# A change to a kernel

A Trainium2 kernel in raw Bass. Each change is traced through the code before it is run; then its result is given, and at the end why.

## The inputs

From the reference program:

~~~python
D_MODEL = 1024
BATCH = 1
SEQ = 128
DEPTH = 1
DEC_BATCH = 1
DEC_SEQ = 512
PAST_LEN = 256
GRID_W = 64
N_HEADS = 8
KV_HEADS = 2
Q_PER_KV = N_HEADS // KV_HEADS
HEAD_DIM = 64
ATTN_WIDTH = N_HEADS * HEAD_DIM
KV_WIDTH = KV_HEADS * HEAD_DIM
Q_BLOCK = 128
ROPE_THETA = 10000.0
ROPE_PAIRS = HEAD_DIM // 4
R_HEADS = 8
R_HEAD_DIM = 64
R_WIDTH = R_HEADS * R_HEAD_DIM
DECAY_RANK = 64
ICLR_RANK = 64
GATE_RANK = 128
R_IN_WIDTH = 3 * R_WIDTH + DECAY_RANK + ICLR_RANK + GATE_RANK
IN_WIDTH = ATTN_WIDTH + 2 * KV_WIDTH + R_IN_WIDTH + 2 * D_MODEL
D_FF = 2816
N_MOD = 6
NORM_EPS = 1e-6
GN_EPS = 64e-5
DECAY_OFFSET = 0.5
kernel_name = "hybrid_dit_attn_rwkv7_prefix_step"
~~~

The reference program's inputs, by name, type and shape:

~~~text
x_prompt: float32 [1, 128, 1024]
x_sample: float32 [1, 512, 1024]
cache_k: float32 [1, 1, 2, 256, 64]
cache_v: float32 [1, 1, 2, 256, 64]
state_rwkv: float32 [1, 1, 2, 8, 64, 64]
c: float32 [1, 1024]
c_ctx: float32 [1024]
w_ada: float32 [1, 1024, 6144]
b_ada: float32 [1, 6144]
norm1_g: float32 [1, 1024]
w_in: float32 [1, 1024, 4608]
q_norm_g: float32 [1, 64]
k_norm_g: float32 [1, 64]
rwkv_conv: float32 [1, 3, 1792]
rwkv_w0: float32 [1, 2, 512]
rwkv_w2: float32 [1, 2, 64, 512]
rwkv_a0: float32 [1, 2, 512]
rwkv_a2: float32 [1, 2, 64, 512]
rwkv_g2: float32 [1, 128, 512]
rwkv_k_k: float32 [1, 512]
rwkv_k_a: float32 [1, 512]
rwkv_r_k: float32 [1, 8, 64]
rwkv_ln_g: float32 [1, 512]
rwkv_ln_b: float32 [1, 512]
w_attn_br: float32 [1, 512, 1024]
w_rwkv_br: float32 [1, 512, 1024]
w_out: float32 [1, 1024, 1024]
norm2_g: float32 [1, 1024]
ffn_up: float32 [1, 1024, 5632]
ffn_conv: float32 [1, 3, 5632]
ffn_down: float32 [1, 2816, 1024]
final_norm_g: float32 [1024]
~~~

## The kernel

This version passes the check below. Parts that the changes do not touch are left out, as marked.

~~~python
from contextlib import ExitStack
import numpy as np
import concourse.bass as bass
from concourse import mybir
ALU = mybir.AluOpType
ACT = mybir.ActivationFunctionType
F32 = mybir.dt.float32
F32R = mybir.dt.float32r
AX = mybir.AxisListType.X
ds = bass.ds
P = 128
D = 1024
KD = D // P
T = 640
LAT, CTX = 512, 128
TP = 644
L0, C0 = 1, 514
HALF = TP // 2
FLAT = 512 - HALF
NT = T // P
NU = 14
FF = 22
NBLK_U, NBLK_Q, NBLK_G = 7, 3, 8
BLK_BR = NBLK_U + NBLK_Q + NBLK_G
BLK_OUT = BLK_BR + 4
BLK_UP = BLK_OUT + 4
NBLK = BLK_UP + FF
WEL = KD * 256
LEVELS = (2, 4, 8, 16, 32, 64)
# ... lines 30 to 35 stand in the diff
                    ("rconv", NU * 3), ("fconv", 2 * FF * 3), ("w0", 8), ("a0", 8), ("kk", 4), ("ka", 4),
                    ("rk", 4), ("lng", 4), ("lnb", 4)):
        at[name] = n
        n += w
    return at, n
def const_columns():
    at, n = {}, 0
    for name, w in (("ident", P), ("ones", P), ("blk", P), ("rot", P), ("sii", P), ("mar", 4 * P),
                    ("m1t", 2 * P), ("lev", len(LEVELS) * 2 * P), ("reset", T), ("cos", LAT), ("sin", LAT)):
        at[name] = n
        n += w
    return at, n
def constants():
    at, n = const_columns()
# ... lines 50 to 70 left out
    lev = []
# ... lines 72 to 87 left out
        self.eng, self.sem, self.base, self.n = eng, sem, 0, 0
# ... lines 89 to 94 left out
    def last(self, ins):
        self.need(self.do(ins))
    def enter(self, i, per):
        self.before, self.per = self.n + 0, per
# ... lines 99 to 103 left out
def build(nc, io):
# ... lines 105 to 107 left out
    par_d, con_d, x_d, wada_d, wblk_d, wdn_d = (io[k] for k in ("par", "con", "x", "wada", "wblk", "wdn"))
# ... lines 109 to 112 left out
    br_s = nc.dram_tensor("branch_scratch", [8, P, TP], F32, kind="Internal").ap()
    ctx = ExitStack()
    ctx.enter_context(nc.allow_non_contiguous_dma(reason="small layouts"))
    spot = [16512]
    top = 229344
    def sb(name, shape, dt=F32):
        n = 4 * int(np.prod(shape[1:]))
        t = nc.alloc_sbuf_tensor_at(name, shape, dt, offset=spot[0])
        spot[0] += (n + 31) // 32 * 32
        assert spot[0] <= top, (name, spot[0])
        return t
    def sem(name):
        return ctx.enter_context(nc.semaphore(name))
    ps = ctx.enter_context(nc.psum_tensor("ps", [P, 8, 512], F32))
    psf = ps[:, :, :].rearrange("p b n -> p (b n)")
    def bank(b, n=512, off=0):
        return psf[:, b * 512 + off:b * 512 + off + n]
    par = sb("par", [P, npar])
    con = sb("con", [P, ncon])
    onesr = sb("onesr", [P, P], F32R)
    modT = sb("modT", [P, 48, 2])
    sc1g = sb("sc1g", [P, KD, 2])
    sc2g = sb("sc2g", [P, KD, 2])
    g1h = sb("g1h", [P, KD, 2])
    g2h = sb("g2h", [P, KD, 2])
    silu_c = sb("silu_c", [P, KD, 2])
# ... lines 139 to 142 left out
    raw = [sb(f"raw{s}", [P, WEL]) for s in range(2)]
# ... lines 144 to 150 left out
    hf = [sb(f"hf{s}", [P, TP]) for s in range(2)]
    rs = sb("rs", [P, TP])
    xr = sqf
    norm_end = spot[0]
    hhi = [sb(f"hhi{k}", [P, TP], F32R) for k in range(KD)]
# ... lines 156 to 162 stand in the diff
    spot[0] = top - 4 * (6 * TP + 2 * T)
    qkv = sb("qkv", [P, 6, TP])
    keep_u = spot[0]
    wdad = sb("wdad", [P, T])
    gdT = sb("gdT", [P, T])
    spot[0] = h_end
# ... lines 169 to 173 left out
    spot[0] = common
# ... lines 175 to 180 left out
    arn = [sb(f"arn{s}", [P, TP]) for s in range(2)]
    rt1 = sb("rt1", [P, LAT])
# ... lines 183 to 188 stand in the diff
    prc = sb("prc", [P, 2, 4, P])
    ptc = sb("ptc", [P, 2, 4, P])
    aT = sb("aT", [P, 4, TP])
    assert spot[0] <= top - 4 * (6 * TP + 2 * T)
    spot[0] = common
# ... lines 194 to 203 left out
    after_kt, spot[0] = spot[0], kt_at
    rwo = [sb(f"rwo{s}", [P, TP]) for s in range(2)]
    spot[0] = after_kt
    ksum = [sb(f"ksum{s}", [P, T]) for s in range(2)]
    ecin = [sb(f"ecin{s}", [P, 3, 2, NT]) for s in range(2)]
    ecol = [sb(f"ecol{s}", [P, 3, 2, NT]) for s in range(2)]
# ... lines 210 to 215 stand in the diff
        abm.append(sb(f"abm{s}", [P, 2, 2, 2, P]))
        tm.append(sb(f"tm{s}", [P, 2, 2, P]))
        rm.append(sb(f"rm{s}", [P, 2, 2, P]))
        hm.append(sb(f"hm{s}", [P, 2, 2, P]))
        xa.append(sb(f"xa{s}", [P, 2, 4, 64]))
        bkt.append(sb(f"bkt{s}", [P, 2, 2, P]))
        slot_end = spot[0]
# ... lines 223 to 228 stand in the diff
    mn = [sb(f"mn{s}", [P, NT, 4, 64]) for s in range(2)]
    assert spot[0] <= keep_u, (spot[0], keep_u)
    spot[0] = temps_at
    tb = [sb(f"tb{j}", [P, T]) for j in range(11)]
    assert spot[0] <= keep_u, (spot[0], keep_u)
# ... lines 234 to 240 stand in the diff
    mhi = [sb(f"mhi{k}", [P, TP], F32R) for k in range(KD)]
    mlo = [sb(f"mlo{k}", [P, TP], F32R) for k in range(KD)]
    spot[0] = norm_end
    x1 = sb("x1", [P, KD, TP])
    x1_end = spot[0]
    h2hi = [sb(f"h2hi{k}", [P, TP], F32R) for k in range(KD)]
    h2lo = [sb(f"h2lo{k}", [P, TP], F32R) for k in range(KD)]
    af = sb("af", [P, FF, TP - 2])
    spot[0] = after_ring
# ... lines 250 to 255 left out
    spot[0] = x1_end
# ... lines 257 to 261 left out
    ident, blk1, rotm, ones = cc("ident"), cc("blk"), cc("rot"), cc("ones")
    sii = cc("sii").rearrange("p (h n) -> p h n", h=2)
    mar = cc("mar", 4 * P).rearrange("p (d a n) -> p d a n", d=2, a=2)
    m1t = cc("m1t", 2 * P).rearrange("p (d n) -> p d n", d=2)
    lev = cc("lev", len(LEVELS) * 2 * P).rearrange("p (l d n) -> p l d n", l=len(LEVELS), d=2)
    reset, cosT, sinT = cc("reset", T), cc("cos", LAT), cc("sin", LAT)
    def pc(name, i=0, n=1):
        return par[:, ds(PC[name] + i, n)]
    def halves(ap, n=TP):
        return ap[:, 0:HALF], ap[:, HALF:n]
    def out_halves(b, n=TP):
        at = b * 512 + FLAT
# ... lines 274 to 278 left out
    par_ld, con_ld, x_ld = sem("par_loaded"), sem("constants_loaded"), sem("x_loaded")
    ada_ld = [sem(f"ada_loaded{s}") for s in range(2)]
    w_ld = [sem(f"weights_loaded{s}") for s in range(2)]
    hi_done, lo_done = sem("weights_hi_split"), sem("weights_lo_split")
# ... lines 283 to 288 stand in the diff
    mod_done, setup_done = sem("mod_ready"), sem("derived_ready")
    dve, act = sem("vector_steps"), sem("scalar_steps")
    barrier = sem("phase_over")
# ... lines 292 to 294 left out
    cache_ld = sem("cache_loaded")
# ... lines 296 to 302 stand in the diff
    rw_ld = [sem(f"rwkv_loaded{s}") for s in range(2)]
# ... lines 304 to 311 left out
    dv_e = [sem(f"epilogue_vector{s}") for s in range(2)]
# ... lines 313 to 319 stand in the diff
    x1_ld = sem("x_again_loaded")
# ... lines 321 to 325 left out
    def phase_over(eng, n):
        eng.drain().then_inc(barrier, 1)
        eng.wait_ge(barrier, 4 * n)
# ... lines 329 to 333 left out
        return (it * NT + t) * len(names) + names.index(name) + 1
# ... lines 335 to 351 stand in the diff
                sp.dma_start(raw[s][:, :], wblk_d[2 * i + s]).then_inc(w_ld[s], 16)
        for s in range(2):
            sp.wait_ge(hi_done, NBLK - 1 + s)
            sp.wait_ge(lo_done, NBLK - 1 + s)
            sp.dma_start(raw[s][:, 0:512], wdn_d[s]).then_inc(wd_ld[s], 16)
        with sp.Fori(1, FF) as i:
            for s in range(2):
                sp.wait_ge(d_hi, 2 * i + s - 1)
                sp.wait_ge(d_lo, 2 * i + s - 1)
                sp.dma_start(raw[s][:, 0:512], wdn_d[2 * i + s]).then_inc(wd_ld[s], 16)
        for k in range(KD):
            sp.wait_ge(yo_done, k + 1)
            sp.dma_start(y_d[k], yout[k % 2][:, :]).then_inc(y_st[k % 2], 16)
        for s in range(2):
            sp.wait_ge(y_st[s], 16 * KD // 2)
    @block.gpsimd
    def _(gp):
# ... lines 369 to 389 left out
        gp.wait_ge(kv_st, 32)
        gp.wait_ge(a_st, 16)
        phase_over(gp, 3)
        for i in range(2):
            for s in range(2):
                for j in range(3):
                    gp.dma_start(uc[s][:, j, :], u_s[2 * i + s + 4 * j]).then_inc(rw_ld[s], 16)
                gp.dma_start(wcur[s][:, :, :], wlow_d[2 * i + s]).then_inc(rw_ld[s], 16)
                gp.dma_start(gcur[s][:, :], g2_d[2 * i + s]).then_inc(rw_ld[s], 16)
                gp.dma_start(stv[s][:, :, :], st_d[2 * i + s]).then_inc(rw_ld[s], 16)
            for s in range(2):
                gp.wait_ge(dv_s, 10 * i + s + 1)
                gp.dma_start(ns_d[2 * i + s], stf[s][:, :, :]).then_inc(ns_st, 16)
            for s in range(2):
                gp.wait_ge(rwo_done, 2 * i + s + 1)
                gp.dma_start(br_s[2 * i + s + 4], rwo[s][:, :]).then_inc(rw_st, 16)
            gp.wait_ge(ns_st, 32 * i + 32)
# ... lines 407 to 415 stand in the diff
            gp.dma_start(gld[f % 2][:, :, :], gate_s[f]).then_inc(gl_ld[f % 2], 16)
        gp.wait_ge(tile_done, 2 * BLK_OUT)
        gp.wait_ge(mf_done, KD)
        gp.wait_ge(m_lo, KD)
        gp.dma_start(x1[:, :, :], x_d).then_inc(x1_ld, 16)
        phase_over(gp, 5)
    @block.tensor
    def _(pe):
        def sum_squares(n):
            outs = out_halves(4)
            for k in range(KD):
                pe.wait_ge(sqs_done, n * KD + k + 1)
                for j, part in enumerate((sqh[k % 2], sql[k % 2])):
                    for o, x in zip(outs, halves(part)):
                        mm = pe.matmul(o, onesr[:, :], x, start=(k == 0 and j == 0), stop=(k == KD - 1 and j == 1))
                mm.then_inc(sq_used, 1)
        def dense_tile(s, j, ks, xh, xl, outs, width, stop=True):
            for n, k in enumerate(ks):
                hi = whi[s][:, k * width + j * P:k * width + j * P + P]
                lo = wlo[s][:, k * width + j * P:k * width + j * P + P]
                first, last = n == 0, n == len(ks) - 1
                for w, x in ((hi, xl[n]), (lo, xh[n]), (hi, xh[n])):
                    for o, v in zip(outs, halves(x)):
                        mm = pe.matmul(o, w, v, start=first, stop=last and w is hi and x is xh[n])
                    first = False
            return mm
        def dense_block(b, s, xh, xl):
            for j in range(2):
                if j == 0:
                    pe.wait_ge(lo_done, b + 1)
# ... lines 446 to 466 stand in the diff
            for s in range(2):
                dense_block(2 * i + s, s, hhi, hlo)
# ... lines 469 to 474 left out
        for j in range(5):
            at = 1024 * (j % 2)
# ... lines 477 to 480 left out
            pe.matmul(psf[:, at + 512:at + TP], blk1, asq[j % 2][:, 512:TP], start=True, stop=True).then_inc(ass_done, 1)
# ... lines 482 to 491 left out
        def scores(n):
            h, qt = n // 4, n % 4
# ... lines 494 to 498 left out
            for part in range(2):
                mm = pe.matmul(bank(2 * (n % 2) + 1, 256), q, kst[:, part, h // 4, 512:768], start=part == 0, stop=part == 1)
            mm.then_inc(s_done, 1)
        scores(0)
        for n in range(32):
            h, qt = n // 4, n % 4
            if n < 31:
                scores(n + 1)
# ... lines 507 to 517 stand in the diff
                for c in range(6):
                    mm = pe.matmul(bank(6 + h % 2)[rows], vt[:, c, 64 * (h // 4):64 * (h // 4) + 64],
                                   pt[h % 2][:, c, :], start=(c == 0), stop=(c == 5))
                mm.then_inc(o_done, 1)
        pe.wait_ge(exp_done, 32)
        for g in range(2):
            for j in range(4):
                h = 4 * g + j
                rows = slice(64 * (h % 2), 64 * (h % 2) + 64)
                mm = pe.matmul(bank(2 * g + j % 2, P, P * (j // 2)), qkv[rows, h // 2, C0:C0 + CTX], k2c[rows, g, :],
                               start=True, stop=True)
            mm.then_inc(s_done, 1)
        for g in range(2):
            pe.wait_ge(prob_done, 33 + g)
            for j in range(4):
                mm = pe.transpose(bank(4 + g, P, P * j), prc[:, g, j, :], ident)
            mm.then_inc(pt_done, 1)
# ... lines 535 to 537 left out
            for j in range(4):
                h = 4 * g + j
                rows = slice(64 * (h % 2), 64 * (h % 2) + 64)
                mm = pe.matmul(bank(6 + g, P, P * (j // 2))[rows], vt[:, 6, 64 * g:64 * g + 64], ptc[:, g, j, :],
                               start=True, stop=True)
            mm.then_inc(o_done, 1)
        phase_over(pe, 3)
        def chunk_stage(it, t, s, name):
# ... lines 546 to 550 left out
                pe.wait_ge(ac_g[s], at_stage(AC_ST, it, tt, n))
# ... lines 552 to 557 stand in the diff
                for n, src in enumerate((kt[s], bt[s])):
                    for d in range(2):
                        for h in range(2):
                            mm = pe.matmul(bank(b + 2 * n + h, 256, 256 * d), src[:, d, tok], ar[s][:, d, t, h, :, :],
                                           start=True, stop=True)
            elif name == "TR":
# ... lines 564 to 569 left out
                for d in range(2):
                    for n, src in enumerate((bt[s], kt[s])):
                        mm = pe.transpose(bank(b + 2, P, P * (2 * d + n)), src[:, d, tok], ident)
# ... lines 573 to 611 left out
            elif name == "MN":
                for d in range(2):
                    for h in range(2):
                        o = bank(b + 2, P, P * (2 * d + h))
                        pe.matmul(o, wu[s][:, d, 2 * h:2 * h + 2, :], bkt[s][:, d, 0, :], start=True, stop=False)
                        mm = pe.matmul(o, vz[s][:, 2 * h:2 * h + 2, :], bkt[s][:, d, 1, :], start=False, stop=True)
            mm.then_inc(pe_g[s], 1)
        pe.wait_ge(low_done, 1)
        with pe.Fori(0, 2) as it:
            for s in range(2):
                pe.wait_ge(rw_ld[s], 96 * it + 96)
                for j in range(5):
                    n = 5 * s + j
                    at = 1024 * (n % 2)
# ... lines 626 to 629 left out
                    else:
                        d, low = (j - 1) // 2, (j - 1) % 2
                        rows = slice(64 * low, 64 * low + 64)
# ... lines 633 to 638 stand in the diff
                        chunk_stage(it, t, s, name)
            for s in range(2):
                pe.wait_ge(ac_g[s], at_stage(AC_ST, it, NT - 1, "MN"))
                pe.wait_ge(dv_g[s], at_stage(DV_ST, it, NT - 1, "QY"))
                for d in range(2):
                    for h in range(2):
                        mm = pe.matmul(bank(4 * s + 3, 64, 64 * d)[64 * h:64 * h + 64], mn[s][:, 4, 2 * d + h, :],
                                       si[s][:, 4, d, h, :], start=True, stop=True)
                mm.then_inc(pe_s, 1)
            for j in range(3):
                for s in range(2):
                    pe.wait_ge(dv_s, 10 * it + 2 + 2 * j + s + 1)
                    for d in range(2):
                        t = j if d == 0 else 3 - j
                        for h in range(2):
                            mm = pe.matmul(bank(4 * s, 64, 64 * d)[64 * h:64 * h + 64], mn[s][:, t, 2 * d + h, :],
# ... lines 655 to 730 left out
    def _(ac):
        st = Steps(ac, act)
        def squares(n, src):
            for k in range(KD):
# ... lines 735 to 739 left out
                    ac.wait_ge(d_evac, k + 1)
# ... lines 741 to 750 stand in the diff
                    ac.wait_ge(h_done, n * KD + k - 1)
                for c, (a, w) in enumerate(((L0, LAT), (C0, CTX))):
# ... lines 753 to 758 stand in the diff
            ac.wait_ge(tile_done, 2 * b - 2)
            ac.wait_ge(w_ld[s], 8 * (b - s) + 16)
            split_hi(b, s)
        ac.wait_ge(par_ld, 16)
# ... lines 763 to 774 stand in the diff
            ac.wait_ge(w_ld[s], 16)
            split_hi(s, s)
        def conv_evac(n, j, wcol, fr, fa, conv_k):
# ... lines 778 to 781 left out
            ac.activation(fa[j][:, :], tile(2 * j), ACT.Identity, scale=wcol).then_inc(tile_evac, 1)
# ... lines 783 to 796 left out
        for b in range(NBLK_U + NBLK_Q, BLK_BR):
            if b + 1 < BLK_BR:
                next_hi(b + 1, (b + 1) % 2)
            for j in range(2):
# ... lines 801 to 804 left out
                ac.activation(gout[j][:, :], tile(2 * j), ACT.Tanh, scale=0.5).then_inc(tile_evac, 1)
        phase_over(ac, 2)
        for j in range(5):
# ... lines 808 to 813 left out
            at = 1024 * (j % 2)
            st.last(ac.activation(arn[j % 2][:, :], psf[:, at:at + TP], ACT.Ln, scale=1.0 / 64, bias=EPS))
            ac.activation(arn[j % 2][:, :], arn[j % 2][:, :], ACT.Exp, scale=-0.5).then_inc(arn_done, 1)
        ac.wait_ge(vt_done, 1)
        ac.activation(vt[:, 0:4, :], bank(6).rearrange("p (t n) -> p t n", t=4), ACT.Copy)
        ac.activation(vt[:, 6, :], bank(7, P), ACT.Copy).then_inc(vt_copied, 1)
        def head_out(h):
# ... lines 821 to 834 stand in the diff
            for j in range(4):
# ... lines 836 to 839 left out
        for g in range(2):
            ac.wait_ge(o_done, 9 + g)
# ... lines 842 to 847 stand in the diff
        with ac.Fori(0, 2) as it:
            for s in range(2):
# ... lines 850 to 853 left out
                ac.activation(tb[0][:, :], uk, ACT.Square, scale=pc("kk", 2 * it + s)).then_inc(ac_prep, 1)
                ac.wait_ge(pe_prep, 10 * it + 5 * s + 1)
                at = 1024 * (5 * s % 2)
                ac.activation(tb[1][:, :], psf[:, at:at + T], ACT.Ln, bias=1e-12).then_inc(prep_read, 1)
                ac.wait_ge(prep_read, 10 * it + 5 * s + 3)
                ac.activation(tb[1][:, :], tb[1][:, :], ACT.Exp, scale=-0.5).then_inc(ac_prep, 1)
                for d in range(2):
                    if d == 1:
                        ac.wait_ge(dv_prep, 10 * it + 5 * s + 3)
                    for j, (dst, bias) in enumerate(((tb[3], hw0), (tb[4], ha0))):
                        n = 1 + 2 * d + j
                        at = 1024 * ((5 * s + n) % 2)
                        ac.wait_ge(pe_prep, 10 * it + 5 * s + n + 1)
                        ac.activation(dst[:, :], psf[:, at:at + T], ACT.Tanh, scale=0.5,
# ... lines 868 to 877 stand in the diff
                        b = 4 * s
                        ac.wait_ge(pe_g[s], at_stage(PE_ST, it, t, name))
                        if name == "TR":
                            src = bank(b + 1, 2 * P).rearrange("p (d h n) -> p d h n", d=2, h=2)
                            for d in range(2):
                                ac.activation(xa[s][:, d, 0:4:3, :], src[:, d], ACT.Copy)
# ... lines 884 to 896 left out
            for s in range(2):
                at = (4 * s + 2) * 512
                ac.wait_ge(pe_e[s], 5 * it + 1)
                ac.activation(ep[s][0][:, :], psf[:, at:at + T], ACT.Copy).then_inc(ac_e[s], 1)
# ... lines 901 to 903 left out
            for s in range(2):
                at = (4 * s + 2) * 512
                ac.wait_ge(pe_e[s], 5 * it + 3)
                ac.activation(ep[s][2][:, :], psf[:, at:at + T], ACT.Ln, scale=1.0 / 64, bias=GN_EPS).then_inc(ln_done, 1)
                ac.wait_ge(ln_done, 2 * it + s + 1)
                ac.activation(ep[s][2][:, :], ep[s][2][:, :], ACT.Exp, scale=-0.5).then_inc(ac_e[s], 1)
# ... lines 910 to 921 stand in the diff
                if b < BLK_UP:
                    next_hi(b, b % 2)
            ac.wait_ge(mf_done, f + 1)
            ac.activation(mhi[f][:, :], m1[f % 2][:, :], ACT.Copy).then_inc(m_hi, 1)
        for b in range(BLK_OUT + 2, BLK_UP):
# ... lines 927 to 935 stand in the diff
            if split:
                next_hi(b + 2, s)
            ac.wait_ge(conv_done, 2 * j0 + NU + 2)
            ac.activation(ftg[:, :], fcg[:, :], ACT.Tanh, scale=0.5).then_inc(tg_done, 1)
        for j0 in range(2):
            up_block(BLK_UP + j0, j0, j0 % 2, j0 == 0, True)
# ... lines 942 to 946 left out
        def down_hi(n, s, k, first):
# ... lines 948 to 951 left out
            ac.activation(dhi[s][:, :], af[:, k, :], ACT.Copy).then_inc(d_hi, 1)
# ... lines 953 to 962 left out
    def _(dv):
        st = Steps(dv, dve)
        TT, STT, TS = dv.tensor_tensor, dv.scalar_tensor_tensor, dv.tensor_scalar
        def split_squares(n):
            for k in range(KD):
# ... lines 968 to 971 left out
                TT(sql[k % 2][:, :], sqf[k % 2][:, :], sqh[k % 2][:, :].bitcast(F32), ALU.subtract).then_inc(sqs_done, 1)
        def modulate(n, src, hi, lo):
            dv.wait_ge(rs_done, n + 1)
            for k in range(KD + 1):
                if k < KD:
                    if k >= 2:
# ... lines 978 to 985 stand in the diff
            TT(wlo[s][:, :], raw[s][:, :], whi[s][:, :].bitcast(F32), ALU.subtract).then_inc(lo_done, 1)
# ... lines 987 to 994 stand in the diff
        st.last(STT(sc, sc, 1.0, cin, ALU.add, ALU.mult))
        TS(sc, sc, 0.5, None, ALU.mult).then_inc(silu_done, 1)
        TS(hw0[:, :, :].rearrange("p k c -> p (k c)"), pc("w0", 0, 8), 0.5, None, ALU.mult)
        TS(ha0[:, :, :].rearrange("p k c -> p (k c)"), pc("a0", 0, 8), 0.5, None, ALU.mult)
        TS(kac[:, 0, :], pc("ka", 0, 4), 0.5, None, ALU.mult)
        TS(kac[:, 1, :], pc("ka", 0, 4), -0.5, 1.0, ALU.mult, ALU.add)
        TS(qg8[:, :], pc("qg"), 0.125, None, ALU.mult)
# ... lines 1002 to 1014 stand in the diff
        next_lo(1, 1)
        def convolve(n, j, taps, fr, fa, outs):
            dv.wait_ge(tile_evac, n + 3)
            st.last(STT(fa[j][:, 1:TP - 1], fr[j][:, 0:TP - 2], taps(0), fa[j][:, 1:TP - 1], ALU.mult, ALU.add))
# ... lines 1019 to 1021 left out
        def u_tile(n, j, dst, wait_stored):
# ... lines 1023 to 1047 left out
        for j in range(5):
# ... lines 1049 to 1071 left out
            else:
# ... lines 1073 to 1082 left out
                ins.then_inc(qst_done, 1)
        def score_max(n):
            dv.wait_ge(s_done, n + 1)
            dv.tensor_reduce(nmax[:, n:n + 1], psf[:, 1024 * (n % 2):1024 * (n % 2) + 768], AX, ALU.max, negate=True)\
                .then_inc(max_done, 1)
        score_max(0)
        for n in range(32):
# ... lines 1090 to 1102 stand in the diff
            for r in range(2):
                ins = dv.tensor_reduce(nmax[:, 32 + 4 * g + r:36 + 4 * g:2], bank(2 * g + r, 2 * P).rearrange("p (h n) -> p h n", h=2),
                                       AX, ALU.max, negate=True)
            ins.then_inc(max_done, 1)
        for g in range(2):
# ... lines 1108 to 1110 left out
            TT(prc[:, g], prc[:, g], r.unsqueeze(2).broadcast_to([P, 4, P]), ALU.mult).then_inc(prob_done, 1)
            dv.wait_ge(pt_done, 33 + g)
# ... lines 1113 to 1127 left out
        def prepare(it, s):
# ... lines 1129 to 1133 left out
            for d in range(2):
# ... lines 1135 to 1160 left out
                STT(bt[s][:, d, :], tb[1][:, :], 0.5, eb[:, :], ALU.mult, ALU.mult).then_inc(dv_prep, 1)
        def chunk_stage(it, t, s, name):
# ... lines 1163 to 1170 left out
            if name in ("AK", "AB"):
                dst, o = (akm, 0) if name == "AK" else (abm, 2)
                for h in range(2):
                    ins = TT(dst[s][:, :, h].rearrange("p d a n -> p d (a n)"), bank(b + o + h).rearrange("p (d n) -> p d n", d=2),
# ... lines 1175 to 1191 stand in the diff
                if l < NL - 1:
                    dv.wait_ge(dv_g[s], at_stage(DV_ST, it, t, "R0" if l == 0 else f"T{l - 1}"))
                    st.last(TT(t1, bank(b + 1), t1, ALU.add))
# ... lines 1195 to 1235 left out
        def epilogue(it):
# ... lines 1237 to 1242 left out
            for s in range(2):
                at = 4 * s * 512
# ... lines 1245 to 1253 left out
                for a, w, c in ((0, LAT, L0), (LAT, CTX, C0)):
                    ins = TT(rwo[s][:, c:c + w], psf[:, at + 1024 + a:at + 1024 + a + w], y[:, a:a + w], ALU.mult)
                ins.then_inc(rwo_done, 1)
        with dv.Fori(0, 2) as it:
# ... lines 1258 to 1263 stand in the diff
                        chunk_stage(it, t, s, name)
# ... lines 1265 to 1276 stand in the diff
        for f in range(KD):
            j = f % 2
            dv.wait_ge(tile_done, 2 * BLK_BR + f + 1)
# ... lines 1280 to 1283 left out
            STT(m2[j][:, :], gld[j][:, 1, :], 1.0, tile(4 * j + 2), ALU.add, ALU.mult).then_inc(tile_evac, 1)
            dv.wait_ge(tile_evac, 2 * BLK_BR + f + 3)
            TT(m1[j][:, :], m1[j][:, :], m2[j][:, :], ALU.add).then_inc(mf_done, 1)
# ... lines 1287 to 1292 left out
        for o in range(KD):
            dv.wait_ge(tile_done, 2 * BLK_OUT + o + 1)
            for c, (a, w) in enumerate(((L0, LAT), (C0, CTX))):
                ins = STT(x1[:, o, a:a + w], tile(2 * (o % 2))[:, a:a + w], g1h[:, o, c:c + 1], x1[:, o, a:a + w],
                          ALU.mult, ALU.add)
            ins.then_inc(tile_evac, 1)
            if o in (1, 3):
                next_lo(BLK_OUT + 2 + o // 2, (o // 2) % 2)
        phase_over(dv, 5)
# ... lines 1302 to 1310 stand in the diff
            if split:
                next_lo(b + 2, s)
            dv.wait_ge(tg_done, j0 + 1)
            st.last(STT(fcg[:, :], ftg[:, :], 1.0, fcg[:, :], ALU.add, ALU.mult))
            TT(af[:, j0, :], fcg[:, :], fcu[:, :], ALU.mult).then_inc(act_done, 1)
# ... lines 1316 to 1385 left out
def program(nc, arrays):
    io = {k: nc.dram_tensor(f"in_{k}", a.shape, F32, kind="ExternalInput").ap() for k, a in arrays.items()}
    io["outs"] = [nc.dram_tensor(f"out_{k}", s, F32, kind="ExternalOutput").ap() for k, s in OUTS]
# ... lines 1389 to 1402 left out
~~~

## The check

Each version is built for the chip and then run in the instruction-level simulator with its race detector on. The run must end, and the outputs must be finite and agree with the reference within bounds. A version can fail by a data race, a semaphore race, a deadlock, NaN or inf, wrong values, a read of memory that it has not written, or a refusal by the build. The simulator fills memory that was never written with NaN and refuses most reads of bytes that still belong to an earlier tile.

## Change 1, to the kernel above

~~~diff
--- before.py
+++ after.py
@@ -30,6 +30,7 @@
 EHALF = float(np.exp(-0.5)) / 2
 EPS, GN_EPS = 1e-6, 64e-5
 STEPS_RWKV = 114
+ADA_EARLY = 4
 def columns():
     at, n = {}, 0
     for name, w in (("c", 16), ("bada", 48), ("g1", 8), ("g2", 8), ("gf", 8), ("qg", 1), ("kg", 1),
@@ -156,7 +157,7 @@
     hlo = [sb(f"hlo{k}", [P, TP], F32R) for k in range(KD)]
     h_end = spot[0]
     xT = sb("xT", [P, KD, TP])
-    modrow = sb("modrow", [2, 6 * D])
+    modrow = sb("modrow", [2, 512 * ADA_EARLY])
     spot[0] = common
     adaw = [sb(f"adaw{s}", [P, KD, 512]) for s in range(2)]
     assert spot[0] <= after_ring
@@ -183,6 +184,7 @@
     rt2 = sb("rt2", [P, LAT])
     pr = [sb(f"pr{s}", [P, 768]) for s in range(2)]
     pt = [sb(f"pt{s}", [P, 6, LAT]) for s in range(2)]
+    rdiag = [sb(f"rdiag{s}", [P, P]) for s in range(2)]
     nmax = sb("nmax", [P, 40])
     lsum = sb("lsum", [P, 40])
     rsum = sb("rsum", [P, 40])
@@ -210,6 +212,7 @@
     si = [sb(f"si{s}", [P, NT, 2, 2, 64]) for s in range(2)]
     vz = [sb(f"vz{s}", [P, 4, 64]) for s in range(2)]
     akm, abm, tm, rm, hm, xa, bkt, ep = [], [], [], [], [], [], [], []
+    chunk_at = spot[0]
     for s in range(2):
         slot_at = spot[0]
         akm.append(sb(f"akm{s}", [P, 2, 2, 2, P]))
@@ -223,6 +226,12 @@
         spot[0] = slot_at
         ep.append([sb(f"ep{s}_{j}", [P, T]) for j in range(4)])
         spot[0] = slot_end
+    chunk_end = spot[0]
+    spot[0] = chunk_at
+    adl = [sb(f"adl{s}", [P, KD, 512]) for s in range(2)]
+    adrow = [sb(f"adrow{s}", [2, 512]) for s in range(2)]
+    assert spot[0] <= chunk_end
+    spot[0] = chunk_end
     wu = [h[:, :, :, :].rearrange("p d h (b n) -> p d (h b) n", b=2) for h in hm]
     temps_at = spot[0]
     qy = [sb(f"qy{s}", [P, NT, 2, 2, P]) for s in range(2)]
@@ -234,7 +243,7 @@
     spot[0] = after_ring
     bhi = [sb(f"bhi{k}", [P, TP], F32R) for k in range(8)]
     blo = [sb(f"blo{k}", [P, TP], F32R) for k in range(8)]
-    bld = [sb(f"bld{s}", [P, TP]) for s in range(2)]
+    bld = [sb(f"bld{s}", [P, TP]) for s in range(8)]
     gld = [sb(f"gld{s}", [P, 2, TP]) for s in range(2)]
     m1 = [sb(f"m1_{s}", [P, TP]) for s in range(2)]
     m2 = [sb(f"m2_{s}", [P, TP]) for s in range(2)]
@@ -283,6 +292,7 @@
     tile_done, tile_evac = sem("product_tile_done"), sem("product_tile_read")
     conv_done = sem("convolved")
     sq_done, sqs_done, sq_used, rs_done = sem("squares_ready"), sem("squares_split"), sem("squares_summed"), sem("rsqrt_ready")
+    hh_done = sem("modulated_hi")
     xr_done, hf_done, h_done = sem("normalized"), sem("modulated"), sem("modulated_split")
     ctanh_done, silu_done = sem("silu_tanh"), sem("silu_ready")
     ada_done, row_done, modt_done = sem("mod_row_product"), sem("mod_row_copied"), sem("mod_turned")
@@ -296,7 +306,7 @@
     asq_done, ass_done, arn_done, aqn_done, arot_done, aq_done = (
         sem("q_squares"), sem("q_square_sums"), sem("q_rsqrt"), sem("q_normed"), sem("q_rotated"), sem("q_roped"))
     vt_done, vt_copied = sem("v_turned"), sem("v_copied")
-    qst_done = sem("qk_parts")
+    qst_done, pt_copied_a = sem("qk_parts"), sem("probs_copied_by_scalar")
     s_done, max_done, exp_done, prob_done, pt_done, pt_copied, o_done, o_copied = (
         sem("scores"), sem("score_max"), sem("exponentials"), sem("probabilities"), sem("probs_turned"),
         sem("probs_copied"), sem("head_out"), sem("head_out_copied"))
@@ -313,7 +323,7 @@
     ac_e = [sem(f"epilogue_scalar{s}") for s in range(2)]
     ln_done = sem("variance_log")
     rwo_done, rw_st, ns_st = sem("rwkv_out"), sem("rwkv_stored"), sem("state_stored")
-    b_ld = [sem(f"branch_loaded{s}") for s in range(2)]
+    b_ld = [sem(f"branch_loaded{s}") for s in range(8)]
     gl_ld = [sem(f"gates_loaded{s}") for s in range(2)]
     b_hi, b_lo = sem("branch_hi"), sem("branch_lo")
     mf_done, m_hi, m_lo = sem("merged"), sem("merged_hi"), sem("merged_lo")
@@ -335,17 +345,28 @@
     @block.sync
     def _(sp):
         sp.dma_start(par[:, :], par_d).then_inc(par_ld, 16)
+        sp.dma_start(adaw[0][:, :, :], wada_d[0]).then_inc(ada_ld[0], 16)
         sp.dma_start(xT[:, :, :], x_d).then_inc(x_ld, 16)
-        for s in range(2):
-            sp.dma_start(adaw[s][:, :, :], wada_d[s]).then_inc(ada_ld[s], 16)
+        sp.dma_start(adaw[1][:, :, :], wada_d[1]).then_inc(ada_ld[1], 16)
+        for n in range(2, ADA_EARLY):
+            sp.wait_ge(ada_done, n - 1)
+            sp.dma_start(adaw[n % 2][:, :, :], wada_d[n]).then_inc(ada_ld[n % 2], 16)
         sp.dma_start(con[:, :], con_d).then_inc(con_ld, 16)
         for s in range(2):
             sp.dma_start(raw[s][:, :], wblk_d[s]).then_inc(w_ld[s], 16)
-        with sp.Fori(1, 6) as i:
-            for s in range(2):
-                sp.wait_ge(ada_done, 2 * i + s - 1)
-                sp.dma_start(adaw[s][:, :, :], wada_d[2 * i + s]).then_inc(ada_ld[s], 16)
-        with sp.Fori(1, NBLK // 2) as i:
+        with sp.Fori(1, BLK_BR // 2 + 1) as i:
+            for s in range(2):
+                sp.wait_ge(hi_done, 2 * i + s - 1)
+                sp.wait_ge(lo_done, 2 * i + s - 1)
+                sp.dma_start(raw[s][:, :], wblk_d[2 * i + s]).then_inc(w_ld[s], 16)
+        for n in range(ADA_EARLY, 12):
+            if n == ADA_EARLY:
+                sp.wait_ge(barrier, 12)
+            if n == ADA_EARLY + 4:
+                sp.wait_ge(rwo_done, 2)
+            sp.wait_ge(ada_done, n - 1)
+            sp.dma_start(adl[n % 2][:, :, :], wada_d[n]).then_inc(ada_ld[n % 2], 16)
+        with sp.Fori(BLK_BR // 2 + 1, NBLK // 2) as i:
             for s in range(2):
                 sp.wait_ge(hi_done, 2 * i + s - 1)
                 sp.wait_ge(lo_done, 2 * i + s - 1)
@@ -407,9 +428,7 @@
             gp.wait_ge(rw_st, 32 * i + 32)
         phase_over(gp, 4)
         for k in range(8):
-            if k >= 2:
-                gp.wait_ge(b_lo, k - 1)
-            gp.dma_start(bld[k % 2][:, :], br_s[k]).then_inc(b_ld[k % 2], 16)
+            gp.dma_start(bld[k][:, :], br_s[k]).then_inc(b_ld[k], 16)
         for f in range(KD):
             if f >= 2:
                 gp.wait_ge(mf_done, f - 1)
@@ -446,21 +465,27 @@
                     pe.wait_ge(hi_done, b + 1)
                 pe.wait_ge(tile_evac, 2 * b + j + 1)
                 dense_tile(s, j, range(KD), xh, xl, out_halves(2 * j), 256).then_inc(tile_done, 1)
+        def ada_block(n, s, w, b):
+            pe.wait_ge(ada_ld[s], 8 * (n - s) + 16)
+            pe.wait_ge(row_done, n + 1)
+            for k in range(KD):
+                mm = pe.matmul(bank(b + s)[0:2], silu_c[:, k, :], w[s][:, k, :], start=(k == 0), stop=(k == KD - 1))
+            mm.then_inc(ada_done, 1)
+        def ada_turn(n, m):
+            pe.wait_ge(row_done, n + 3)
+            for j in range(4):
+                mm = pe.transpose(bank(6, 2, 8 * m + 2 * j), adrow[m % 2][0:2, j * P:j * P + P], ident[0:2, 0:2])
+            mm.then_inc(modt_done, 1)
+        pe.wait_ge(silu_done, 1)
         pe.wait_ge(setup_done, 1)
         sum_squares(0)
-        pe.wait_ge(silu_done, 1)
-        with pe.Fori(0, 6) as i:
-            for s in range(2):
-                pe.wait_ge(ada_ld[s], 16 * i + 16)
-                pe.wait_ge(row_done, 2 * i + s + 1)
-                for k in range(KD):
-                    mm = pe.matmul(bank(2 + s)[0:2], silu_c[:, k, :], adaw[s][:, k, :],
-                                   start=(k == 0), stop=(k == KD - 1))
-                mm.then_inc(ada_done, 1)
-        pe.wait_ge(row_done, 14)
-        for j in range(48):
+        for n in range(ADA_EARLY):
+            ada_block(n, n % 2, adaw, 2)
+        pe.wait_ge(row_done, ADA_EARLY + 2)
+        pe.wait_ge(con_ld, 16)
+        for j in range(4 * ADA_EARLY):
             mm = pe.transpose(bank(6, 2, 2 * j), modrow[0:2, j * P:j * P + P], ident[0:2, 0:2])
-        mm.then_inc(modt_done, 1)
+        mm.then_inc(modt_done, ADA_EARLY - 1)
         phase_over(pe, 1)
         pe.wait_ge(h_done, KD)
         with pe.Fori(0, BLK_BR // 2) as i:
@@ -507,11 +532,14 @@
             pe.wait_ge(prob_done, n + 1)
             if n >= 1:
                 pe.wait_ge(pt_copied, n)
+                pe.wait_ge(pt_copied_a, n)
             for c in range(6):
-                mm = pe.transpose(psf[:, 2048 + c * P:2048 + c * P + P], pr[n % 2][:, c * P:c * P + P], ident)
+                mm = pe.matmul(bank(4 + c // 3, P, P * (c % 3)), pr[n % 2][:, c * P:c * P + P], rdiag[n % 2][:, :],
+                               start=True, stop=True)
             mm.then_inc(pt_done, 1)
             if qt == 3:
                 pe.wait_ge(pt_copied, n + 1)
+                pe.wait_ge(pt_copied_a, n + 1)
                 if h >= 2:
                     pe.wait_ge(o_copied, h - 1)
                 rows = slice(64 * (h % 2), 64 * (h % 2) + 64)
@@ -552,6 +580,7 @@
             if name == "KAB":
                 if t == 0:
                     pe.wait_ge(dv_prep, 10 * it + 10)
+                    pe.wait_ge(mod_done, it + 2)
                 else:
                     dv("QY", t - 1)
                     ac("MN", t - 1)
@@ -633,6 +662,12 @@
                         w, x = wcur[s][rows, d, :], wdad[rows, :]
                     pe.matmul(psf[:, at:at + 512], w, x[:, 0:512], start=True, stop=True)
                     pe.matmul(psf[:, at + 512:at + T], w, x[:, 512:T], start=True, stop=True).then_inc(pe_prep, 1)
+                    if j in (2, 4):
+                        m = 2 * s + j // 2 - 1
+                        if m:
+                            ada_turn(4 * it + ADA_EARLY + m - 1, m - 1)
+                        ada_block(4 * it + ADA_EARLY + m, m % 2, adl, 4)
+            ada_turn(4 * it + ADA_EARLY + 3, 3)
             for t in range(NT):
                 for name in PE_ST:
                     for s in range(2):
@@ -741,10 +776,12 @@
                 if k >= 2:
                     ac.wait_ge(sqs_done, n * KD + k - 1)
                 ac.activation(sqf[k % 2][:, :], src[:, k, :], ACT.Square).then_inc(sq_done, 1)
+            if n == 1:
+                next_hi(BLK_UP, 0)
             ac.wait_ge(sq_used, (n + 1) * KD)
             st.last(ac.activation(rs[:, :], tile(4), ACT.Ln, scale=1.0 / D, bias=EPS))
             ac.activation(rs[:, :], rs[:, :], ACT.Exp, scale=-0.5).then_inc(rs_done, 1)
-        def modulate(n, scale, shift_at):
+        def modulate(n, scale, shift_at, hi):
             for k in range(KD):
                 ac.wait_ge(xr_done, n * KD + k + 1)
                 if k >= 2:
@@ -753,6 +790,8 @@
                     ins = ac.activation(hf[k % 2][:, a:a + w], xr[k % 2][:, a:a + w], ACT.Identity,
                                         scale=scale[:, k, c:c + 1], bias=modT[:, shift_at + k, c:c + 1])
                 ins.then_inc(hf_done, 1)
+                ac.wait_ge(hf_done, n * KD + k + 1)
+                ac.activation(hi[k][:, :], hf[k % 2][:, :], ACT.Copy).then_inc(hh_done, 1)
         def split_hi(b, s):
             ac.activation(whi[s][:, :], raw[s][:, :], ACT.Copy).then_inc(hi_done, 1)
         def next_hi(b, s):
@@ -763,12 +802,11 @@
         ac.activation(silu_c[:, :, :].rearrange("p k c -> p (k c)"), pc("c", 0, 16), ACT.Tanh, scale=0.5).then_inc(ctanh_done, 1)
         squares(0, xT)
         ac.nop().then_inc(row_done, 2)
-        with ac.Fori(0, 6) as i:
-            for s in range(2):
-                ac.wait_ge(ada_done, 2 * i + s + 1)
-                ac.activation(modrow[0:2, ds((2 * i + s) * 512, 512)], bank(2 + s)[0:2], ACT.Copy).then_inc(row_done, 1)
+        for n in range(ADA_EARLY):
+            ac.wait_ge(ada_done, n + 1)
+            ac.activation(modrow[0:2, n * 512:n * 512 + 512], bank(2 + n % 2)[0:2], ACT.Copy).then_inc(row_done, 1)
         ac.wait_ge(mod_done, 1)
-        modulate(0, sc1g, 0)
+        modulate(0, sc1g, 0, hhi)
         phase_over(ac, 1)
         ac.nop().then_inc(tile_evac, 2)
         for s in range(2):
@@ -821,14 +859,23 @@
             rows = slice(64 * (h % 2), 64 * (h % 2) + 64)
             ac.wait_ge(o_done, h + 1)
             ac.activation(aT[rows, h // 2, L0:L0 + LAT], bank(6 + h % 2)[rows], ACT.Copy).then_inc(o_copied, 1)
+        def turned_half(n):
+            ac.wait_ge(pt_done, n + 1)
+            if n >= 8:
+                ac.wait_ge(o_done, n // 4 - 1)
+            ac.activation(pt[n // 4 % 2][:, 3:6, n % 4 * P:n % 4 * P + P], bank(5, 3 * P).rearrange("p (c n) -> p c n", c=3),
+                          ACT.Copy).then_inc(pt_copied_a, 1)
         for n in range(32):
             ac.wait_ge(max_done, n + 1)
             if n >= 2:
                 ac.wait_ge(pt_done, n - 1)
             ac.activation(pr[n % 2][:, :], psf[:, 1024 * (n % 2):1024 * (n % 2) + 768], ACT.Exp,
                           bias=nmax[:, n:n + 1], accum_out=lsum[:, n:n + 1]).then_inc(exp_done, 1)
+            if n:
+                turned_half(n - 1)
             if n % 4 == 1 and n > 4:
                 head_out(n // 4 - 1)
+        turned_half(31)
         head_out(7)
         for g in range(2):
             ac.wait_ge(max_done, 33 + g)
@@ -842,6 +889,11 @@
             ac.activation(aT[:, 2 * g:2 * g + 2, C0:C0 + CTX], bank(6 + g, 2 * P).rearrange("p (k n) -> p k n", k=2),
                           ACT.Copy).then_inc(o_copied, 1)
         phase_over(ac, 3)
+        def ada_row(it, m):
+            n = 4 * it + ADA_EARLY + m
+            ac.wait_ge(ada_done, n + 1)
+            ac.wait_ge(modt_done, n - 2)
+            ac.activation(adrow[m % 2][:, :], bank(4 + m % 2)[0:2], ACT.Copy).then_inc(row_done, 1)
         ac.activation(wdad[0:64, :], wdad[0:64, :], ACT.Tanh)
         ac.activation(gdT[:, :], gdT[:, :], ACT.Tanh, scale=0.5).then_inc(low_done, 1)
         ac.nop().then_inc(prep_read, 2)
@@ -868,10 +920,13 @@
                                       bias=bias[:, 2 * it + s, d:d + 1]).then_inc(prep_read, 1)
                     ac.wait_ge(dv_prep, 10 * it + 5 * s + 2 + 2 * d)
                     ci, cx = tb[6], tb[7]
+                    if d == 1 or s == 1:
+                        ada_row(it, 2 * s + d - 1)
                     for dst, src, sg in ((tb[8], cx, 1.0), (tb[9], ci, 1.0), (tb[10], ci, -1.0)) if d == 0 else \
                             ((tb[8], ci, -1.0), (tb[9], cx, -1.0), (tb[10], cx, 1.0)):
                         ac.activation(dst[:, :], src[:, :], ACT.Exp, scale=sg)
                     ac.activation(ecol[s][:, :, d, :], ecin[s][:, :, d, :], ACT.Exp).then_inc(ac_prep, 1)
+            ada_row(it, 3)
             for t in range(NT):
                 for name in AC_ST:
                     for s in range(2):
@@ -910,12 +965,12 @@
             for s in range(2):
                 ac.wait_ge(rwo_done, 2 * it + s + 1)
         phase_over(ac, 4)
-        for k in range(8):
-            ac.wait_ge(b_ld[k % 2], 16 * (k // 2 + 1))
-            ac.activation(bhi[k][:, :], bld[k % 2][:, :], ACT.Copy).then_inc(b_hi, 1)
         for b in range(BLK_BR, BLK_BR + 2):
             ac.wait_ge(w_ld[b % 2], 8 * (b - b % 2) + 16)
             split_hi(b, b % 2)
+        for k in range(8):
+            ac.wait_ge(b_ld[k], 16)
+            ac.activation(bhi[k][:, :], bld[k][:, :], ACT.Copy).then_inc(b_hi, 1)
         for f in range(KD):
             if f % 2 == 1:
                 b = BLK_BR + 2 + f // 2
@@ -927,9 +982,8 @@
             next_hi(b, b % 2)
         phase_over(ac, 5)
         squares(1, x1)
-        modulate(1, sc2g, 24)
-        for b in range(BLK_UP, BLK_UP + 2):
-            next_hi(b, b % 2)
+        modulate(1, sc2g, 24, h2hi)
+        next_hi(BLK_UP + 1, 1)
         def up_block(b, j0, s, first, split):
             for j in range(2):
                 conv_evac(2 * b + j, j, pc("fconv", 6 * j0 + 3 * j + 1), fraw, facc, None if first else 2 * j0 + NU + j - 1)
@@ -978,8 +1032,7 @@
                         dv.wait_ge(hf_done, n * KD + k - 1)
                     TT(xr[k % 2][:, :], src[:, k, :], rs[:, :], ALU.mult).then_inc(xr_done, 1)
                 if k:
-                    dv.wait_ge(hf_done, n * KD + k)
-                    st.last(dv.tensor_copy(hi[k - 1][:, :], hf[(k - 1) % 2][:, :]))
+                    dv.wait_ge(hh_done, n * KD + k)
                     TT(lo[k - 1][:, :], hf[(k - 1) % 2][:, :], hi[k - 1][:, :].bitcast(F32), ALU.subtract).then_inc(h_done, 1)
         def next_lo(b, s):
             dv.wait_ge(hi_done, b + 1)
@@ -987,8 +1040,7 @@
         def borders(t):
             for a, n in ((0, 1), (L0 + LAT, 1), (C0 + CTX, 2)):
                 dv.memset(t[:, a:a + n], 0.0)
-        dv.wait_ge(con_ld, 16)
-        dv.tensor_copy(onesr[:, :], ones).then_inc(setup_done, 1)
+        dv.memset(onesr[:, :].bitcast(F32), 1.0).then_inc(setup_done, 1)
         dv.wait_ge(par_ld, 16)
         dv.wait_ge(ctanh_done, 1)
         sc, cin = silu_c[:, :, :].rearrange("p k c -> p (k c)"), pc("c", 0, 16)
@@ -1002,13 +1054,15 @@
         for s in range(2):
             dv.memset(hf[s][:, :], 0.0)
         split_squares(0)
-        dv.wait_ge(modt_done, 1)
-        st.last(TT(modT[:, :, :], bank(6, 96).rearrange("p (k c) -> p k c", c=2),
-                   pc("bada", 0, 48).unsqueeze(2).broadcast_to([P, 48, 2]), ALU.add))
-        for dst, at, g in ((sc1g, 8, "g1"), (sc2g, 32, "g2")):
-            STT(dst[:, :, :], modT[:, at:at + KD, :], 1.0, pc(g, 0, KD).unsqueeze(2).broadcast_to([P, KD, 2]), ALU.add, ALU.mult)
-        TS(g1h[:, :, :], modT[:, 16:16 + KD, :], 0.5, None, ALU.mult)
-        TS(g2h[:, :, :], modT[:, 40:40 + KD, :], 0.5, None, ALU.mult).then_inc(mod_done, 1)
+        def mod_columns(at):
+            return TT(modT[:, ds(at, 16), :], bank(6, 32).rearrange("p (k c) -> p k c", c=2),
+                      pc("bada", at, 16).unsqueeze(2).broadcast_to([P, 16, 2]), ALU.add)
+        def one_plus(dst, at, g):
+            return STT(dst[:, :, :], modT[:, at:at + KD, :], 1.0, pc(g, 0, KD).unsqueeze(2).broadcast_to([P, KD, 2]),
+                       ALU.add, ALU.mult)
+        dv.wait_ge(modt_done, ADA_EARLY - 1)
+        st.last(mod_columns(0))
+        one_plus(sc1g, 8, "g1").then_inc(mod_done, 1)
         modulate(0, xT, hhi, hlo)
         phase_over(dv, 1)
         next_lo(0, 0)
@@ -1090,13 +1144,15 @@
             h, qt = n // 4, n % 4
             dv.wait_ge(exp_done, n + 1)
             st.last(dv.reciprocal(rsum[:, n:n + 1], lsum[:, n:n + 1]))
-            TS(pr[n % 2][:, :], pr[n % 2][:, :], rsum[:, n:n + 1], None, ALU.mult).then_inc(prob_done, 1)
+            if n >= 2:
+                dv.wait_ge(pt_done, n - 1)
+            TS(rdiag[n % 2][:, :], ident, rsum[:, n:n + 1], None, ALU.mult).then_inc(prob_done, 1)
             if n < 31:
                 score_max(n + 1)
             dv.wait_ge(pt_done, n + 1)
             if h >= 2:
                 dv.wait_ge(o_done, h - 1)
-            dv.tensor_copy(pt[h % 2][:, :, qt * P:qt * P + P], psf[:, 2048:2048 + 768].rearrange("p (c n) -> p c n", c=6))\
+            dv.tensor_copy(pt[h % 2][:, 0:3, qt * P:qt * P + P], bank(4, 3 * P).rearrange("p (c n) -> p c n", c=3))\
                 .then_inc(pt_copied, 1)
         for g in range(2):
             dv.wait_ge(s_done, 33 + g)
@@ -1175,17 +1231,14 @@
                              mar.rearrange("p d a n -> p d (a n)"), ALU.mult)
             elif name == "R0":
                 dv.wait_ge(dv_g[s], at_stage(DV_ST, it, t, "AB"))
-                for d in range(2):
-                    ins = TT(rm[s][:, d], abm[s][:, d, :, 0, :], m1t[:, d].unsqueeze(1).broadcast_to([P, 2, P]), ALU.mult)
-                st.last(ins)
+                st.last(TT(rm[s][:, :, :, :], abm[s][:, :, :, 0, :], m1t.unsqueeze(2).broadcast_to([P, 2, 2, P]), ALU.mult))
                 r4 = rm[s][:, :, :, :].rearrange("p d h n -> p (d h) n")
                 st.last(TT(r4, r4, ident.unsqueeze(1).broadcast_to([P, 4, P]), ALU.add))
                 ins = dv.transpose(tm[s][:, :, :, :].rearrange("p d h n -> p (d h n)"), rm[s][:, :, :, :].rearrange("p d h n -> p (d h n)"))
             elif name[0] == "E":
                 l = int(name[1])
-                for d in range(2):
-                    ins = TT(hm[s][:, d], bank(b, 256, 256 * d).rearrange("p (h n) -> p h n", h=2),
-                             lev[:, l, d].unsqueeze(1).broadcast_to([P, 2, P]), ALU.mult)
+                ins = TT(hm[s][:, :, :, :], bank(b).rearrange("p (d h n) -> p d h n", d=2, h=2),
+                         lev[:, l].unsqueeze(2).broadcast_to([P, 2, 2, P]), ALU.mult)
             elif name[0] == "T":
                 l = int(name[1])
                 t1, r1 = (x[s][:, :, :, :].rearrange("p d h n -> p (d h n)") for x in (tm, rm))
@@ -1258,6 +1311,8 @@
             st.enter(it, STEPS_RWKV)
             for s in range(2):
                 prepare(it, s)
+            dv.wait_ge(modt_done, 4 * it + ADA_EARLY + 3)
+            mod_columns(16 * it + 16).then_inc(mod_done, 1)
             for t in range(NT):
                 for name in DV_ST:
                     for s in range(2):
@@ -1265,12 +1320,16 @@
             states(it)
             epilogue(it)
             st.leave(2)
+        dv.wait_ge(mod_done, 3)
+        one_plus(sc2g, 32, "g2")
+        TS(g1h[:, :, :], modT[:, 16:16 + KD, :], 0.5, None, ALU.mult)
+        TS(g2h[:, :, :], modT[:, 40:40 + KD, :], 0.5, None, ALU.mult)
         phase_over(dv, 4)
+        for b in range(BLK_BR, BLK_BR + 2):
+            next_lo(b, b % 2)
         for k in range(8):
             dv.wait_ge(b_hi, k + 1)
-            TT(blo[k][:, :], bld[k % 2][:, :], bhi[k][:, :].bitcast(F32), ALU.subtract).then_inc(b_lo, 1)
-        for b in range(BLK_BR, BLK_BR + 2):
-            next_lo(b, b % 2)
+            TT(blo[k][:, :], bld[k][:, :], bhi[k][:, :].bitcast(F32), ALU.subtract).then_inc(b_lo, 1)
         def merged_lo(f):
             dv.wait_ge(m_hi, f + 1)
             TT(mlo[f][:, :], m1[f % 2][:, :], mhi[f][:, :].bitcast(F32), ALU.subtract).then_inc(m_lo, 1)
@@ -1302,9 +1361,9 @@
         for s in range(2):
             dv.memset(hf[s][:, :], 0.0)
         split_squares(1)
+        next_lo(BLK_UP, 0)
         modulate(1, x1, h2hi, h2lo)
-        for b in range(BLK_UP, BLK_UP + 2):
-            next_lo(b, b % 2)
+        next_lo(BLK_UP + 1, 1)
         def up_block(b, j0, s, split):
             for j, dst in ((0, fcu), (1, fcg)):
                 convolve(2 * b + j, j, lambda q, j=j: pc("fconv", 6 * j0 + 3 * j + q), fraw, facc, ((1, TP - 2, dst[:, :]),))
~~~

### Trace

1. The hunks, in order.
- `ADA_EARLY = 4`; `modrow` shrinks to 2048 columns.
- `rdiag[2]` is added in the attention region.
- `adl[2]` and `adrow[2]` are laid over the chunk slots.
- `bld` and `b_ld` go from 2 to 8.
- `hh_done` and `pt_copied_a` are new.
- SP: `adaw` loads 0..3, then weights 2..19, then `adl` loads 4..11, then the remaining weights.
- gp: the `b_lo` wait goes.
- PE: `ada_block` and `ada_turn` use banks 4, 5, 6 during preparation. The probability transpose becomes a product with `rdiag` into banks 4 and 5. KAB gains a `mod_done` wait.
- ACT: it writes `hi[k]` in modulate, adds `turned_half` and `ada_row`, and splits weights before branches.
- DVE: `onesr` comes from a memset, the `con_ld` wait goes, `mod_columns` is added, R0's mask product and E become single instructions, and g1h, g2h and sc2g are made later.

2. Space of the overlay. One slot is akm 4096 + abm 4096 + tm 2048 + rm 2048 + hm 2048 + xa 2048 + bkt 2048 = 18432 bytes; two are 36864. `adl` takes 2*16384 = 32768 and `adrow` 2*2048 = 4096, together 36864. `assert spot[0] <= chunk_end` holds with equality. The attention total with `rdiag` (1024 bytes more) cannot be formed, since its lines are left out. The merge region is 44 single rows of 2576 bytes, each rounded up to 2592, and two `gld` tensors of 5152, together 124352 bytes after `after_ring`. The visible items put `after_ring` near 86 KB, so the end is near 210 KB, under 229344.

3. Early adaLN. Does PE wait for something SP has not issued? SP loads n=2 at `ada_done` 1 and n=3 at 2. PE waits on `ada_ld[s]` for 16, 16, 32, 32, and on `row_done` 1, 2, 3, 4 against the nop's 2 plus copies. SP issues con after `ada_done` 2, and PE waits for con only after block 3. No cycle. The turns wait for `row_done` 6 = 2+4. `modt_done` becomes 3.

4. DVE lost `dv.wait_ge(con_ld, 16)`. Who orders its later reads of `ident`, `lev`, cos? `dv.wait_ge(modt_done, 3)` follows PE's `con_ld` wait, and the constants shown are first read after it. `onesr` is filled with 1.0 before `setup_done`; 1.0 is exact in any rounding. Whether the builder objects to an F32R operand written through an F32 bitcast, the Trainium skill does not say. This stays a small doubt.

5. Modulate. At k ACT writes hf, waits for its own `hf_done` k+1, writes `hi[k]` and raises `hh_done`. DVE waits for `hh_done` k before `lo[k-1]`. ACT's rewrite of hf at k>=2 needs `h_done` k-1, which is `lo[k-2]` finished. The borders of hf come from the DVE memset, before the awaited `xr_done`. At n=1, `next_hi(BLK_UP, 0)` precedes the wait for `sq_used`; DVE's `next_lo` waits for `hi_done` 27, which that call raises. No circular wait.

6. SP weight order. The first Fori runs i=1..9, blocks 2..19, waiting up to `hi_done` 18, reached in phase 2. The second starts at i=10 and needs `hi_done` 19, raised in phase 5. The adaLN loads between need barrier 12 (phase 3 over, 4 engines) and `rwo_done` 2, and neither depends on blocks 20 and up.

7. Late adaLN counts. Block n raises `ada_done` to n+1, its copy raises `row_done` to n+3, its turn raises `modt_done` to n. For n=4: `ada_ld[0]` 8*4+16 = 48, the third load. For n=11: 8*10+16 = 96, the sixth on slot 1. `ada_row` waits for `modt_done` n-2, so turn n-2 has read that `adrow`. DVE waits for 7 and then 11, the last turns.

8. Can PE and ACT block each other here? At s=0, j=4 PE issues the fifth `pe_prep`, then `ada_turn(4)` waits for row 4. ACT's `ada_row(it, 0)` comes at d=1 after needing only `pe_prep` 5. At s=1, j=2 PE has given `pe_prep` 8; ACT reaches `ada_row(it, 1)` after n=1,2, needing 8. At s=1, j=4 ACT needs 10, already given. `ada_row(it, 3)` answers the last turn. No cycle.

9. Overlay lifetime. Chunk writers start only after KAB, which waits for `dv_prep` and `mod_done` it+2; `mod_columns` raises that after turn 3, so `adl` and `adrow` are free. For it=1, SP waits for `rwo_done` 2, the last DVE operation of both epilogues, before overwriting the slots. Load n=6 waits for `ada_done` 5, block 4 finished.

10. Banks 4..6 beside preparation, which uses 0..3 in the printed lines. KAB for s=1 writes 4..7 after `mod_done`. In it=1, block 8's first write follows `ada_ld`, itself after `rwo_done` 2, so epilogue reads are over. The PSUM rule by bank and quadrant, as the Trainium skill's PSUM page states it, is kept: ACT reads 4 or 5 only after `ada_done`, and DVE reads 6 after the last turn.

11. Values. The turns write bank 6 columns 8m+2j, 0..31; `bank(6, 32)` reads 16 columns by 2. `at` = 16, then 32, so modT is covered as 0..15, 16..31, 32..47. `mod_done` reaches 3 before sc2g, g1h and g2h are formed; all are used after phase 4.

12. Attention. The product gives sum over q' of pr[q', key]*rdiag[q', q] = pr[q, key]/lsum[q], the normalized transpose. The `rdiag` rewrite waits for `pt_done` n-1. Each bank takes three disjoint 128-column outputs, `start=True`, none accumulating over another.

13. Progress of `turned_half`. ACT at n=8 does exp(8), then half 7. exp(8) needs `max_done` 9, which DVE gives before its own copy wait, from scores(8), issued before PE's transposes of 7. PE then waits for `pt_copied_a` 8. Half 8 waits for `o_done` 1, given after n=3. `head_out(0)` at n=5 needs `o_done` 1, which needed half 3, done at n=4. The tail: half 31, then `head_out(7)`. DVE reads bank 4, ACT bank 5; PE waits for both.

14. R0 and E. abm is [d, h, a, n]; `[:, :, :, 0, :]` gives d, h, n, and the mask repeats over h. Three free dims fit `s3s3d3_tt` if partitions are counted apart, as the SBUF page's operand description has it. Step counts stay: one `st.last` replaces one in R0 and `mod_columns` in the loop uses none, so 114 holds.

15. Merge. Each bld slot has its own semaphore and single load. x1 may overlie early branch buffers, but its load waits for `tile_done` 2*BLK_OUT; mhi and mlo moved farther up.

16. Weighing. The riskiest access is the `adl` load over the chunk slots in it=1, closed by `sp.wait_ge(rwo_done, 2)`. Left over are the bitcast memset and the uncounted attention space. No fault follows from the printed lines, so a pass is expected.

Verdict before the run: it passes the check (chance of passing: 80 in 100).

### Result

The version passed the check.

## Why change 1 passed

A near version failed with a data race:

~~~text
PsumBankConflict: PSUM bank conflict (core 0): PE WRITE(ps) and the earlier DVE READ(ps) both use PSUM bank 6, partitions 0-31, and nothing orders them: the earlier instruction is DVE instruction #401 and engine PE is only synchronized with DVE instructions through #400.
Prior Instruction I-6522 : DVE TensorTensor out=[dt.float32@modT_52_set:R[DVE_tmp_6537][[96, 128], [1, 32]]] in=[dt.float32@ps_set+3072:[[4096, 128], [1, 32]], dt.float32@par_49_set:R[DVE_tmp_6529][[300, 128], [1, 16], [0, 2]]] op=AluOpType.add  update:S[mod_ready]++1
[cut]
~~~

From that version to this one:

~~~diff
--- before.py
+++ after.py
@@ -581,4 +581,5 @@
                 if t == 0:
                     pe.wait_ge(dv_prep, 10 * it + 10)
+                    pe.wait_ge(mod_done, it + 2)
                 else:
                     dv("QY", t - 1)
~~~

The easiest place to break is PSUM bank 6 when preparation gives way to the chunk stages. `ada_turn` fills it, DVE's `mod_columns(16 * it + 16)` reads it, and PE's first `KAB` for s=1 writes it again: `bank(b + 2 * n + h, 256, 256 * d)` with b=4, n=1, h=0 is bank 6.

`pe.wait_ge(dv_prep, 10 * it + 10)` covers only the end of `prepare`, and the `mod_columns` add comes after it on DVE. `pe.wait_ge(mod_done, it + 2)` covers the add. `mod_done` is 1 after the early part, 2 after the first trip's add and 3 after the second's, so waits for 2 and 3 match exactly.

The near version lacks only that wait. Its message names DVE's read of `ps_set+3072` (element 3072 = 6 * 512), updating `mod_ready`, as instruction #401, while PE is synchronized through #400. That fits a `dv_prep` wait that ends one instruction short. The PE instruction is not named; it is likely this `KAB` product.

The message supplies the failure. The rule is the Trainium skill's PSUM page: two engines must be kept apart by bank and 32-partition quadrant. On trn2 an overlap raises `PSUM_COLLISION` and readers mostly get wrong data; the near version on a chip is not run.

The trace in hindsight. The forecast was right. Step 10 decided it: "KAB for s=1 writes 4..7 after `mod_done`" is the order whose removal gives the near version's race, and steps 9 and 11 give the counts 2 and 3 behind it. Step 16 ranked the `adl` load as the riskiest access; the near run shows the bank 6 handover breaking when one wait is missing. 

The pass settles, for this build and simulator, the F32R memset through a bitcast in step 4 and the attention space in step 2. The `after_ring` figure near 86 KB in step 2 rested on left-out lines, and the end address built on it did too.

To carry over. When work is added after an engine's last counted preparation step and reads a PSUM bank that the next stage overwrites, check that what the next writer waits for covers the added read too, and count that semaphore for each trip.
